# A change to a kernel

A Trainium2 kernel in raw Bass. Each change is traced through the code before it is run; then its result is given, and at the end why.

## The inputs

From the reference program:

~~~python
D_MODEL = 1024
BATCH = 1
SEQ = 512
DEPTH = 1
ATT_GROUPS = ((128, 1), (512, 4), (2048, 16))
ATT_HEADS_PER_GROUP = 4
ATT_HEADS = ATT_HEADS_PER_GROUP * len(ATT_GROUPS)
ATT_HEAD_DIM = 128
ATT_BLOCK = 128
ATT_W = ATT_HEADS * ATT_HEAD_DIM
ATT_OUT_W = ATT_HEADS_PER_GROUP * ATT_HEAD_DIM
RET_HEADS = 4
RET_QK_DIM = D_MODEL // RET_HEADS
RET_V_DIM = 2 * D_MODEL // RET_HEADS
RET_QK_W = RET_HEADS * RET_QK_DIM
RET_V_W = RET_HEADS * RET_V_DIM
RET_CHUNK = 128
D_FF = 4 * D_MODEL
IN_SPLITS = (ATT_W, ATT_W, ATT_W, RET_QK_W, RET_QK_W, RET_V_W, RET_V_W, D_MODEL, D_MODEL)
IN_W = sum(IN_SPLITS)
EPS = 1e-6
DEPTH_2 = 2
N_A_LAYERS = DEPTH_2 // 2
N_B_LAYERS = DEPTH_2 - N_A_LAYERS
EXPAND = 2
CONV_D = EXPAND * D_MODEL
CONV_WIDTH = 3
N_HEADS = 16
HEAD_DIM = D_MODEL // N_HEADS
N_KV_GROUPS = 4
HEADS_PER_GROUP = N_HEADS // N_KV_GROUPS
ATTN_D = N_HEADS * HEAD_DIM
KV_D = N_KV_GROUPS * HEAD_DIM
N_BRANCH = 3
N_KV_STREAMS = 6
ROT_DIM = HEAD_DIM // 4
N_LOCAL = 2
def setup_inputs(seed=0):
    out = dict(first_inputs(seed))
    for name, value in second_inputs(seed + 1).items():
        if name != "x":
            out[name + "_2"] = value
    return out
def setup_inputs(seed=0):
    import zlib
    import numpy as np
    out = dict(_drawn_inputs(seed))
    spreads = {}
    factors = {'norm1_g': 2.975,
     'q_norm_g': 8.0,
     'k_norm_g': 8.0,
     'ret_gn_g': 7.076,
     'ret_gn_b': 7.146,
     'norm2_g': 2.84,
     'a_norm_2': 21.392,
     'kv_norm_2': 64.0,
     'cmp_pos_k_2': 64.0,
     'cmp_w1_k_2': 27.696,
     'cmp_w2_k_2': 28.568,
     'cmp_pos_v_2': 124.109,
     'b_norm_2': 64.0,
     'final_norm_2': 162.093,
     'w_kv_2': 3.305,
     'cmp_w1_v_2': 8.0,
     'cmp_w2_v_2': 6.757,
     'b_w_in_2': 3.22,
     'b_w_out_2': 3.173}
    for name, (base, spread) in spreads.items():
        noise = np.random.default_rng([zlib.crc32(name.encode()), seed]).standard_normal(out[name].shape)
        drawn = base * np.exp(spread * noise) if base else spread * noise
        out[name] = jnp.asarray(drawn.astype(out[name].dtype))
    for name, factor in factors.items():
        out[name] = (out[name] * factor).astype(out[name].dtype)
    return out
~~~

## The kernel

This version passes the check below. Parts that the changes do not touch are left out, as marked.

~~~python
from contextlib import ExitStack
import numpy as np
import concourse.bass as bass
from concourse import mybir
F32 = mybir.dt.float32
F32R = mybir.dt.float32r
BF16 = mybir.dt.bfloat16
ALU = mybir.AluOpType
ACT = mybir.ActivationFunctionType
AX = mybir.AxisListType.X
S = 512
D = 1024
EPS = 1e-6
BIG = 1e30
NRAW = 3
NSPLIT = 2
TURN = (1, 4, 4)
ATT_SCALE = 128 ** -0.5
NSA_SCALE = 64 ** -0.5
VECS = {}
# ... lines 21 to 27 left out
def constants():
    f = np.float32
    i = np.arange(128)
    ident = np.eye(128, dtype=f)
    base = np.concatenate([ident, np.ones((128, 128), f)], 1)
    d = (i[:, None] - i[None, :]).astype(f)
    cur = np.where(d >= 0, d, f(BIG)).astype(f)
# ... lines 35 to 41 stand in the diff
        lg = np.log(f(1.0) - f(2.0) ** f(-5.0 - h)).astype(f)
        df = (q[None, :] - i[:, None]).astype(f)
        dec.append(np.where(df >= 0, np.exp(lg * np.maximum(df, 0)) / 16, 0).astype(f))
    dec = np.concatenate(dec, 1).astype(f)
    inv = (f(500000.0) ** (-np.arange(0, 16, 2, dtype=f) / f(16))).astype(f)
    ang = (np.arange(S, dtype=f)[None, :] * inv[:, None]).astype(f)
    cos, sin = np.ones((128, S), f), np.zeros((128, S), f)
    rot = np.zeros((128, 128), f)
# ... lines 50 to 60 left out
    for qb in range(4):
# ... lines 62 to 67 left out
class Op:
    def __init__(self, eng, fn, waits):
        self.eng, self.fn, self.waits, self.signals, self.where = eng, fn, waits, False, None
class Prog:
    def __init__(self, nc, ctx):
        self.nc, self.ctx = nc, ctx
        self.q = {e: [] for e in ("pe", "act", "dve", "pool", "sp")}
        self.sem = {e: ctx.enter_context(nc.semaphore(f"s_{e}")) for e in self.q}
# ... lines 76 to 85 left out
    def dma(self, eng, sem, out, in_, *waits):
        if sem not in self.dsem:
            self.dsem[sem] = [self.ctx.enter_context(self.nc.semaphore(f"d_{sem}")), 0]
        o = self.op(eng, lambda e: e.dma_start(out, in_), *waits)
        self.dsem[sem][1] += 16
        o.where = (*self.dsem[sem], 16)
        return o
    def last(self):
        return [self.q[e][-1] for e in ("pe", "act", "dve", "pool") if self.q[e]]
    def count(self):
        for e, ops in self.q.items():
            n = 0
            for o in ops:
                if o.where is None and o.signals:
                    n += 1
                    o.where = (self.sem[e], n, 1)
    def play(self, e, eng):
        seen = {}
        for o in self.q[e]:
            need = {}
            for w in o.waits:
                s, v, _ = w.where
# ... lines 108 to 113 left out
            if o.where is not None:
                ins.then_inc(o.where[0], o.where[2])
class Pool:
    def __init__(self, aps, free=()):
        self.items = [(ap, list(free)) for ap in aps]
    def take(self):
        assert self.items, "all in use"
        return self.items.pop(0)
    def give(self, ap, *ops):
        self.items.append((ap, list(ops)))
# ... lines 124 to 131 stand in the diff
def skew(gens):
    active = []
    for g in gens:
        started = [g] if next(g, g) is not g else []
        active = started + [a for a in active if next(a, a) is not a]
        yield
    while active:
        active = [a for a in active if next(a, a) is not a]
        yield
# ... lines 141 to 144 left out
def program(nc, ctx, a, out):
    P = Prog(nc, ctx)
    def sb(name, shape, dt=F32, c=ctx):
        return c.enter_context(nc.sbuf_tensor(name, shape, dt))
    banks = Pool([ctx.enter_context(nc.psum_tensor(f"bank{i}", [128, 512], F32)) for i in range(8)])
    def mm(o, pairs, *waits, start=True, stop=True):
        op = None
        for n, (l, r, *w) in enumerate(pairs):
            s0, s1 = start and n == 0, stop and n == len(pairs) - 1
            op = P.op("pe", lambda e, l=l, r=r, s0=s0, s1=s1: e.matmul(o, l, r, start=s0, stop=s1),
                      *(waits if n == 0 else ()), *w)
        return op
    def tp(o, i, *waits):
        return P.op("pe", lambda e: e.transpose(o, i, ident), *waits)
    def act(o, i, f, *waits, bias=None, scale=1.0, accum=None):
        kw = {} if bias is None else {"bias": bias}
        if accum is not None:
            kw["accum_out"] = accum
        return P.op("act", lambda e: e.activation(o, i, f, scale=scale, **kw), *waits)
    def cp(eng, o, i, *waits):
        if eng == "act":
            return P.op("act", lambda e: e.copy(o, i), *waits)
        return P.op(eng, lambda e: e.tensor_copy(o, i), *waits)
    def tt(o, x, y, op, *waits, eng="dve"):
        return P.op(eng, lambda e: e.tensor_tensor(o, x, y, op), *waits)
    def ts(o, x, s1, op0, s2, op1, *waits, eng="dve"):
        return P.op(eng, lambda e: e.tensor_scalar(o, x, s1, s2, op0, op1) if op1 is not None
                    else e.tensor_scalar(o, x, s1, None, op0), *waits)
    def stt(o, x, s, y, op0, op1, *waits):
        return P.op("dve", lambda e: e.scalar_tensor_tensor(out=o, in0=x, scalar=s, in1=y, op0=op0, op1=op1), *waits)
    def red(o, x, op, *waits):
        return P.op("dve", lambda e: e.tensor_reduce(o, x, AX, op), *waits)
    def recip(o, x, *waits):
        return P.op("dve", lambda e: e.reciprocal(o, x), *waits)
    def memset(ap, v, *waits):
        return P.op("dve", lambda e: e.memset(ap, v), *waits)
    base = sb("base", [128, 256])
    ident, ones = base[:, 0:128], base[:, 128:256]
    vec = sb("vec", [128, NVEC])
    eps = sb("eps", [128, 1])
    xT = sb("xT", [128, 8, S])
# ... lines 186 to 191 left out
    tmps = Pool([sb(f"tmp{i}", [128, S]) for i in range(6)])
    def v_(name, j=None):
        lo, hi = VECS[name]
# ... lines 195 to 197 left out
    plan = []
    def w_rows(w, r0, K, c0, C):
        return w[r0:r0 + K * 128, c0:c0 + C].rearrange("(k p) c -> p k c", p=128)
    def want(name, w, r0, K, c0, C):
        plan.append((name, K, C, [(lambda t, K=K, C=C: t[:, 0:K * C].rearrange("p (k c) -> p k c", k=K),
                                   w_rows(w, r0, K, c0, C))], True))
# ... lines 204 to 243 left out
    for n, part in enumerate(("ck", "cv", "ks", "vs", "kw", "vw")):
        want((part,), a["w_kv_2"], 0, 8, n * 256, 256)
    for part in "kv":
        for c in range(2):
            plan.append((("w1" + part, c), 8, 256,
                         [(lambda t: t[:, :].rearrange("p (l c) -> p l c", l=8),
                           w_rows(a[f"cmp_w1_{part}_2"], c * 1024, 8, 0, 256))], False))
# ... lines 251 to 259 stand in the diff
            want_q(p, c)
    for c in range(4):
        want(("nz", c), bw, 0, 8, 1072 + c * 256, 256)
    for c in range(4):
        want(("bo", c), a["b_w_out_2"], 0, 8, c * 256, 256)
    class Stream:
        def __init__(self):
# ... lines 267 to 273 stand in the diff
                n = self.loaded
                if n < len(plan) and (n < NRAW or n - NRAW in self.raw_free):
                    for dst, src in plan[n][3]:
                        self.load[n] = P.dma("sp", f"raw{n % NRAW}", dst(raw[n % NRAW]), src,
                                             self.raw_free.get(n - NRAW))
# ... lines 279 to 294 stand in the diff
            n = self.cur
            assert plan[n][0] == name, (plan[n][0], name)
            self.cur += 1
            self.pump()
            K = plan[n][1]
            if not plan[n][4]:
                return n, raw[n % NRAW][:, :].rearrange("p (l c) -> p l c", l=K), [self.load[n]]
            hi, lo, ready = self.parts[n]
            return (n, hi.rearrange("p (k c) -> p k c", k=K), lo.rearrange("p (k c) -> p k c", k=K), ready)
        def release(self, n, op):
            if plan[n][4]:
                self.done[n] = [op]
            else:
                self.raw_free[n] = [op]
            self.pump()
    ph = ExitStack()
    xn = sb("xn", [128, 4, D], F32, ph)
# ... lines 312 to 322 stand in the diff
                next(gen)
        except StopIteration as e:
            return e.value
    def col_parts(ch, c0, xs, bank, free):
        _, hi, lo, ready = ch
        for k, (h, l, rdy) in enumerate(xs):
            m = mm(bank[:, :], three(hi[:, k, c0:c0 + 128], lo[:, k, c0:c0 + 128], h, l, False, *rdy),
                   ready, free, start=(k == 0), stop=(k == len(xs) - 1))
            yield
        return m
    def row_parts(ch, C, xs, rows, o, free):
        _, hi, lo, ready = ch
        for k, (h, l, rdy) in enumerate(xs):
            m = mm(o, three(hi[:, k, 0:C], lo[:, k, 0:C], rows(h), rows(l), True, *rdy),
                   ready, free, start=(k == 0), stop=(k == len(xs) - 1))
# ... lines 338 to 342 left out
    def row_tile(*args):
        return finish(row_parts(*args))
# ... lines 345 to 348 left out
    x_ready = [None] * 8
    state = {"rs_free": None, "xs": None, "sq": None, "bank": None}
# ... lines 351 to 359 left out
    def square(k):
        add_square()
        t, tfree = tmps.take()
        state["sq"] = k, t, act(t[:, :], xT[:, k, :], ACT.Square, x_ready[k], tfree)
    def norm(gname, again=False):
        if not again:
            add_square()
            bank = state["bank"]
            sd = act(rs[:, :], bank[:, :], ACT.Sqrt, state["m"], ready_eps, state["rs_free"], bias=eps[:, 0:1],
                     scale=1.0 / D)
            banks.give(bank, sd)
            state["rs"] = recip(rs[:, :], rs[:, :], sd)
        free = [P.q["pe"][-1]]
        xs = []
        for k in range(8):
            t, tfree = tmps.take()
            n = stt(t[:, :], xT[:, k, :], v_(gname, k), rs[:, :], ALU.mult, ALU.mult,
                    x_ready[k], state["rs"], ready_vec, tfree)
            r = split_to(xh[:, k, :], xl[:, k, :], t[:, :], n, free)
            tmps.give(t, r[1], r[0])
            xs.append((xh[:, k, :], xl[:, k, :], r))
        state["rs_free"] = n
        state["xs"] = xs
    for k in range(8):
        bank, bfree = banks.take()
        for b in range(4):
# ... lines 386 to 392 stand in the diff
    top = ExitStack()
    oa = sb("oa", [128, 4, S], F32, top)
    yb = sb("yb", [128, 8, S], F32, top)
    mid = ExitStack()
    qk = Pool([sb(f"qk{i}", [128, S], F32, mid) for i in range(8)], fence)
    vN = Pool([sb(f"vN{i}", [128, 4, S], F32, mid) for i in range(2)], fence)
    oa_ready = [None] * 4
    def order(ap, R):
        return ap.rearrange("p (i r) -> p r i", r=R) if R > 1 else ap.rearrange("p (r i) -> p r i", r=1)
# ... lines 402 to 408 stand in the diff
        ptb = Pool([sb(f"pt{i}", [128, 7 * 128], F32, ph) for i in range(2)], fence)
        st = sb("st", [128, 4, 48], F32, ph)
        den, nmx, mx, rden = (st[:, i, :] for i in range(4))
        o_ready = {}
        den_ready = []
        def qk_tile(ch, c0, gname, head, R, give):
            bank, bfree = banks.take()
            m = yield from col_parts(ch, c0, state["xs"], bank, bfree)
            give.append(m)
            t, tfree = tmps.take()
# ... lines 419 to 425 left out
            o, ofree = qk.take()
# ... lines 427 to 431 left out
        def project_qk(g, c, got):
            before = None
            for part, gname in (("q", "q_norm_g"), ("k", "k_norm_g")):
                ch = W.get(part, g, c)
                for j in range(2):
                    got[part, j] = []
                    t = qk_tile(ch, j * 128, gname, g * 4 + c * 2 + j, TURN[g], got[part, j])
                    while next(t) != "next":
                        yield
                    if j == 1:
                        W.release(ch[0], got[part, j][0])
                    if before is not None:
                        run(before)
                    before = t
                    yield
            run(before)
        def project_v(name, g, rows, got):
            vv, vfree = vN.take()
            got["v"] = (vv, [], [])
            for c in range(2):
                ch = W.get(name, g, c)
                for b in range(4):
                    bank, bfree = banks.take()
                    m = yield from row_parts(ch, 256, state["xs"], rows(b), bank[:, 0:256], bfree)
                    if b == 3:
                        W.release(ch[0], m)
# ... lines 458 to 465 stand in the diff
            for name in ("rq", "rk"):
                ch = W.get(name, h)
                for j in range(2):
                    o, ofree = qk.take()
                    bank, bfree = banks.take()
                    m = yield from col_parts(ch, j * 128, state["xs"], bank, bfree)
                    if j == 1:
                        W.release(ch[0], m)
                    e = cp("act" if j else "dve", o[:, :], bank[:, :], m, ofree)
                    banks.give(bank, e)
                    got[name, j] = o, e
        def chain(*gens):
            for g in gens:
                yield from g
        def head(g, h, q, k, v):
            (qT, qr), (kT, kr), (vv, vr, v_used) = q, k, v
            R = TURN[g]
            H = g * 4 + h
# ... lines 484 to 486 left out
            last = []
# ... lines 488 to 514 left out
            for b in range(4):
                e = act(scv[:, b, :], scv[:, b, :], ACT.Exp, r2, bias=nmx[:, H * 4 + b:H * 4 + b + 1],
                        scale=ATT_SCALE, accum=den[:, H * 4 + b:H * 4 + b + 1])
# ... lines 518 to 522 left out
            ev = []
# ... lines 524 to 537 left out
            for b in range(4):
# ... lines 539 to 544 left out
                else:
                    ps = [(vv[:, b, hd], pt[:, b * 128:(b + 1) * 128])]
                m = mm(o, ps, ev, vr, bfree)
            ptb.give(pt, m)
            o_ready[H] = cp("act", order(og[H], R), blocks(bank[:, :], R), m, fence)
            banks.give(bank, o_ready[H])
# ... lines 551 to 613 stand in the diff
    fence = P.last()
    yb_ready = [None] * 8
    with ExitStack() as ph:
        dec = sb("dec", [128, S], F32, ph)
        dec_v = a["c_dec"].rearrange("p (h t) -> p h t", h=4)
        ready_dec = P.dma("act", "dec", dec[:, :], dec_v[:, 0, :], fence)
        sT = [sb(f"rsT{kb}", [128, S - 128 * kb], F32, ph) for kb in range(4)]
        oN = sb("roN", [128, 4, S], F32, ph)
# ... lines 622 to 624 left out
        free = {"s": fence, "o": fence, "or": fence}
        def gate_tiles(h, c, sils):
            ch = W.get("rg", h, c)
            for j in range(2):
                bank, bfree = banks.take()
                m = col_tile(ch, j * 128, state["xs"], bank, bfree)
                t, tfree = tmps.take()
# ... lines 632 to 635 left out
        for h in range(4):
            qT, kT = [ret["rq", j] for j in range(2)], [ret["rk", j] for j in range(2)]
            rv, vr, _ = ret["v"]
# ... lines 639 to 683 left out
            ret = {}
# ... lines 685 to 702 left out
    fence = P.last()
    def tiles(name, xs, nj, use, count):
        for c in range(count):
            ch = W.get(*name, c)
            for j in range(nj):
                bank, bfree = banks.take()
                m = col_tile(ch, j * 128, xs, bank, bfree)
                e = use(c * nj + j, bank, m)
                banks.give(bank, *e)
            W.release(ch[0], m)
    def add_x(f, bank, m):
        x_ready[f] = tt(xT[:, f, :], xT[:, f, :], bank[:, :], ALU.add, m, x_ready[f], x_free)
# ... lines 715 to 720 left out
        ys = []
# ... lines 722 to 744 left out
        fence = P.last()
# ... lines 746 to 748 left out
        x_free = state["rs_free"]
        squares = True
        tiles(("wo",), ys, 2, add_x, 4)
    top.close()
    fence = P.last()
    norm("norm2_g")
    with ExitStack() as ph:
# ... lines 756 to 758 left out
        for f in range(2):
# ... lines 760 to 769 left out
            x_free = state["rs_free"]
            squares = f == 1
            tiles(("down", f), hs, 1, add_x, 8)
            h_free = [P.q["pe"][-1]]
    fence = P.last()
    norm("a_norm_2")
    with ExitStack() as ph:
# ... lines 777 to 779 left out
        for t, _ in vps.items:
            memset(t[:, 0:2], 0.0, fence)
        zero = P.q["dve"][-1]
        ys = []
        kept = {}
        def use_c(f, bank, m):
            t, tfree = vps.take()
            kept[f] = (t, act(t[:, 2:], bank[:, :], ACT.Copy, m, tfree, zero))
            return [kept[f][1]]
        def use_u(f, bank, m):
            vp, r = kept[f]
            u = tt(vp[:, 2:], vp[:, 2:], bank[:, :], ALU.mult, m, r)
            t, tfree = tmps.take()
# ... lines 793 to 820 left out
        x_free = state["rs_free"]
        tiles(("ao",), ys, 1, add_x, 8)
    fence = P.last()
    norm("kv_norm_2")
    ph3 = ExitStack()
    oo = sb("oo", [128, 4, D], F32, ph3)
    nq = [sb(f"nq{p}", [128, 2, 4, S], F32, ph3) for p in range(2)]
    ph = ExitStack()
# ... lines 829 to 834 left out
    idb, cab = cb[:, 0:128], cb[:, 128:256]
    r1 = cp("dve", idb, ident, fence, ready_base)
    r2 = cp("dve", cab, causal, ready_cn)
    ready_cb = [r1, r2]
# ... lines 839 to 843 left out
    ksT = sb("ksT", [128, 2, 2, S], F32, ph)
    vsN = sb("vsN", [128, 2, 4, 256], F32, ph)
    gts = sb("gts", [128, 4, 16, 3], F32, ph)
    z1 = memset(vcB[:, :, :, :], 0.0, fence)
    z2 = memset(kcT[:, :, :], 0.0, fence)
    kc_ready, vc_ready, ks_ready, vs_ready = [], [], {}, {}
    ph2 = ExitStack()
    Ab = nq[0][:, 0, :, :].rearrange("p (a b) (c d) -> p a b c d", a=2, c=2)
    Fb = [nq[1][:, n, :, :].rearrange("p (a b) (c d) -> p a b c d", a=2, c=2) for n in range(2)]
    hid = sb("hid", [128, 2, 2, 2, 32], F32, ph2)
    ab_free, f_ready = fence, []
    for n, part in enumerate("kv"):
        ch = W.get("c" + part)
        ar = []
        pos = v_(f"cmp_pos_{part}_2")
        for p in range(2):
            bank, bfree = banks.take()
            m = col_tile(ch, p * 128, state["xs"], bank, bfree)
            for x in range(2):
                ar.append(tt(Ab[:, :, p, x, :].rearrange("p a (n r) -> p a n r", r=8),
                             bank[:, :].rearrange("p (n r a) -> p a n r", r=8, a=2),
                             pos[:, x * 16:x * 16 + 16].rearrange("p (r a) -> p a r", a=2).unsqueeze(2)
                             .broadcast_to([128, 2, 32, 8]), ALU.add, m, ab_free, ready_vec))
            banks.give(bank, ar[-1])
        W.release(ch[0], m)
# ... lines 869 to 874 stand in the diff
            ci, w, wr = W.get("w1" + part, c)
            for l8 in range(8):
                src = Fb[n][:, :, :, c, :].rearrange("p f g (n r) -> p (f g) n r", r=8)[:, :, c:c + 31, l8]
                for mt in range(2):
                    bank, bfree = acc[mt]
# ... lines 880 to 886 stand in the diff
                          bank[:, 0:124].rearrange("p (g n) -> p g n", g=4), ACT.Gelu_apprx_tanh, m, fence))
            banks.give(bank, hr[-1])
        bank, bfree = banks.take()
        if n == 0:
# ... lines 891 to 896 stand in the diff
            for p in range(2):
                for f in range(2):
                    g = p * 2 + f
                    for j in range(4):
                        m = mm(bank[32 * j:32 * j + 32, g * 64:(g + 1) * 64],
                               [(hid[:, mt, f, p, :], w2[:, 1, mt, :]) for mt in range(2)], hr, ready_w2, bfree)
            for j in range(4):
                vc_ready.append(cp("dve", vcB[32 * j:32 * j + 32, :, j, :],
                                   bank[32 * j:32 * j + 32, 0:256].rearrange("p (g d) -> p g d", g=4), m, z1))
            banks.give(bank, *vc_ready)
    def rope(dst, bank, m, keep_to, *free):
# ... lines 908 to 911 left out
        t, tfree = tmps.take()
# ... lines 913 to 918 left out
    for n, (pk, pv) in enumerate((("ks", "vs"), ("kw", "vw"))):
        ch = W.get(pk)
        for p in range(2):
            bank, bfree = banks.take()
            m = col_tile(ch, p * 128, state["xs"], bank, bfree)
            if p == 1:
                W.release(ch[0], m)
            t, tfree = tmps.take()
            _, ks_ready[n, p] = rope(ksT[:, n, p, :], bank, m, t[:, :], tfree, fence)
            tmps.give(t, ks_ready[n, p], P.q["pe"][-1])
        ch = W.get(pv)
        for b in range(4):
            bank, bfree = banks.take()
            m = row_tile(ch, 256, state["xs"], lambda ap, b=b: ap[:, b * 128:(b + 1) * 128], bank[:, 0:256], bfree)
# ... lines 933 to 943 stand in the diff
        bank, bfree = banks.take()
        m = row_tile(ch, 48, state["xs"], lambda ap, b=b: ap[:, b * 128:(b + 1) * 128], bank[:, 0:48], bfree)
# ... lines 946 to 951 stand in the diff
    pP = tmps
    pT = Pool([sb(f"nT{i}", [128, S], F32, ph4) for i in range(3)], fence2)
    small = Pool([sb(f"sl{i}", [128, 64], F32, ph4) for i in range(2)], fence2)
    q_ready = {}
    def queries(p):
        for c in range(2):
            ch = W.get("nq", p, c)
# ... lines 959 to 965 left out
    def compressed(p, qb):
        sl = slice(qb * 128, qb * 128 + 128)
        s, sfree = cs.take()
        w, wfree = small.take()
# ... lines 970 to 992 left out
        bank, bfree = banks.take()
# ... lines 994 to 997 left out
        e = cp("act", t[:, 0:256], bank[:, 0:256], m, t2free)
        banks.give(bank, e)
        yield
        bank, bfree = banks.take()
        for f in range(2):
            m = mm(bank[:, f * 256:f * 256 + 256],
                   [(t[:, f * 128:f * 128 + 128], vcB[:, p * 2 + f, :, :].rearrange("p j d -> p (j d)"))],
                   e, vc_ready, z1, bfree)
# ... lines 1006 to 1049 stand in the diff
        w, ob, done = box["w"], box["o"], box["done"]
        m = [x for d in done for x in d]
        rc = recip(w[:, 0:16], w[:, 32:48], m)
# ... lines 1053 to 1059 stand in the diff
                   w[:, 16 + n * 8:24 + n * 8].unsqueeze(2).broadcast_to([128, 8, 64]), ALU.mult, rw, tfree)
            banks.give(ob[n][0], u)
            last = tt(os_, os_, t[:, :].rearrange("p (h d) -> p h d", h=8), ALU.add, u, last)
            tmps.give(t, last)
        o_done[p, qb] = last
        small.give(w, u)
    def items(p):
# ... lines 1067 to 1076 stand in the diff
        for c in range(4):
            ch = W.get("nz", c)
            for j in range(2):
                f = c * 2 + j
                bank, bfree = banks.take()
                m = yield from col_parts(ch, j * 128, state["xs"], bank, bfree)
                if j == 1:
                    W.release(ch[0], m)
                z_ready[f] = act(nq[0][:, f // 4, f % 4, :], bank[:, :], ACT.Silu, m, free)
                banks.give(bank, z_ready[f])
# ... lines 1087 to 1095 stand in the diff
        next(both)
# ... lines 1097 to 1108 stand in the diff
        b2, b2free = banks.take()
        for qb in range(4):
            m2 = tp(b2[:, qb * 128:(qb + 1) * 128], oo[:, qb, f * 128:(f + 1) * 128], o_done[f // 4, qb], b2free)
        u = tt(t[:, :], b2[:, :], nq[0][:, f // 4, f % 4, :], ALU.mult, m2, z_ready[f], tfree)
        banks.give(b2, u)
# ... lines 1114 to 1149 stand in the diff
    @block.sync
    def _(e):
        P.play("sp", e)
    @block.scalar
    def _(e):
        P.play("act", e)
    @block.vector
    def _(e):
        P.play("dve", e)
    @block.gpsimd
    def _(e):
        P.play("pool", e)
    @block.tensor
    def _(e):
# ... lines 1164 to 1194 left out
~~~

## The check

Each version is built for the chip and then run in the instruction-level simulator with its race detector on. The run must end, and the outputs must be finite and agree with the reference within bounds. A version can fail by a data race, a semaphore race, a deadlock, NaN or inf, wrong values, a read of memory that it has not written, or a refusal by the build. The simulator fills memory that was never written with NaN and refuses most reads of bytes that still belong to an earlier tile. The race detector takes semaphore waits and drains, with what follows from them, as order. Queue order serves between TensorE's matmuls and transposes, except in the row-tile case below; on another engine it does not order a compute instruction's write after an earlier compute instruction's read, whatever the distance. It also counts as data races, when nothing orders them, two engines on one PSUM bank and 32-partition quadrant, reads included; two matmuls from different row tiles of one tiling mode into one bank and quadrant; and two Pool instructions in which different Q7 cores both read or both write the same 16 partitions, the cores being counted from each operand's start partition. A wait on an engine's compute instruction covers its earlier compute instructions. Most reads of SBUF or PSUM bytes last written under another tensor's name are refused, padding included.

## Change 1, to the kernel above

~~~diff
--- before.py
+++ after.py
@@ -35,7 +35,15 @@
     prev = np.where(d <= 0, d + 128, f(BIG)).astype(f)
     none = np.full((128, 128), BIG, f)
     d2 = np.where((d >= 0) & (i[:, None] % 4 == i[None, :] % 4), d * 4, f(BIG)).astype(f)
-    dist = np.concatenate([none, cur, prev, cur, prev, cur, np.where(d >= 0, d * 4, f(BIG)).astype(f), d2], 1).astype(f)
+    pick = np.zeros((128, 3, 4, 4), f)
+    spread = np.zeros((128, 4, 128), f)
+    for h in range(4):
+        spread[h, h] = 1
+        for g in range(3):
+            for b in range(4):
+                pick[(g * 4 + h) * 4 + b, g, b, h] = 1
+    pick, spread = pick.reshape(128, 48), spread.reshape(128, 512)
+    dist = np.concatenate([none, cur, prev, cur, prev, cur, np.where(d >= 0, d * 4, f(BIG)).astype(f), d2, pick, spread], 1).astype(f)
     dec = []
     q = np.arange(S)
     for h in range(4):
@@ -124,8 +132,8 @@
 def run(gen):
     for _ in gen:
         pass
-def weave(main, fill, n):
-    for _ in main:
+def weave(main, fill):
+    for n in main:
         for _ in range(n):
             next(fill, None)
     run(fill)
@@ -251,9 +259,8 @@
     bw = a["b_w_in_2"]
     def want_q(p, c):
         plan.append((("nq", p, c), 8, 256,
-                     [(lambda t, i=i, f=f: t[:, :].rearrange("p (k i f c) -> p k i f c", k=8, i=2, f=2)[:, :, i, f, :],
-                       w_rows(bw, 0, 8, p * 512 + f * 256 + c * 128 + i * 64, 64))
-                      for i in range(2) for f in range(2)], True))
+                     [(lambda t, f=f: t[:, :].rearrange("p (k f c) -> p k f c", k=8, f=2)[:, :, f, :],
+                       w_rows(bw, 0, 8, p * 512 + f * 256 + c * 128, 128)) for f in range(2)], "heads"))
     want(("gate",), bw, 0, 8, 1024, 48)
     for p in range(2):
         for c in range(2):
@@ -267,7 +274,7 @@
             self.loaded, self.split, self.cur = 0, 0, 0
             self.load, self.parts, self.raw_free, self.done = {}, {}, {}, {}
             self.order = [n for n, p in enumerate(plan) if p[4]]
-        def pump(self):
+        def pump(self, split=True):
             moved = True
             while moved:
                 moved = False
@@ -279,16 +286,22 @@
                     self.loaded += 1
                     moved = True
                 j = self.split
-                if j < len(self.order) and self.order[j] in self.load and (
+                if split and j < len(self.order) and self.order[j] in self.load and (
                         j < NSPLIT or self.order[j - NSPLIT] in self.done):
                     n = self.order[j]
                     m = plan[n][1] * plan[n][2]
                     free = self.done.get(self.order[j - NSPLIT]) if j >= NSPLIT else None
                     r, hi, lo = raw[n % NRAW][:, 0:m], wh[j % NSPLIT][:, 0:m], wl[j % NSPLIT][:, 0:m]
-                    h = cp("act", hi, r, self.load[n], free)
-                    l = tt(lo, r, hi, ALU.subtract, h, free)
-                    self.parts[n] = (hi, lo, [h, l])
-                    self.raw_free[n] = [l]
+                    if plan[n][4] == "heads":
+                        cut = [(r.rearrange("p (k f i c) -> p i k f c", k=8, f=2, i=2)[:, i],
+                                *(t.rearrange("p (k i f c) -> p i k f c", k=8, f=2, i=2)[:, i] for t in (hi, lo)))
+                               for i in range(2)]
+                    else:
+                        cut = [(r, hi, lo)]
+                    hs = [cp("act", t, x, self.load[n], free) for x, t, _ in cut]
+                    ls = [tt(u, x, t, ALU.subtract, hs, free) for x, t, u in cut]
+                    self.parts[n] = (hi, lo, hs + ls)
+                    self.raw_free[n] = [ls[-1]]
                     self.split += 1
                     moved = True
         def get(self, *name):
@@ -312,11 +325,13 @@
     ld = [P.dma("sp", f"x{b}", xn[:, b, :], a["x"][0, b * 128:(b + 1) * 128, :]) for b in range(4)]
     ready_vec = P.dma("sp", "vec", vec[:, :], a["vecs"])
     W = Stream()
-    W.pump()
+    W.pump(split=False)
     def three(h, l, xh_, xl_, flip=False, *w):
         if flip:
             return [(xh_, h, *w), (xh_, l), (xl_, h)]
         return [(h, xh_, *w), (h, xl_), (l, xh_)]
+    def natural(b):
+        return lambda ap: ap[:, b * 128:(b + 1) * 128]
     def finish(gen):
         try:
             while True:
@@ -386,7 +401,9 @@
             t = tp(bank[:, b * 128:(b + 1) * 128], xn[:, b, k * 128:(k + 1) * 128], ld[b], bfree, ready_base)
         x_ready[k] = cp("dve", xT[:, k, :], bank[:, :], t)
         banks.give(bank, x_ready[k])
+    for k in range(8):
         square(k)
+    W.pump()
     norm("norm1_g")
     ph.close()
     fence = P.last()
@@ -402,7 +419,10 @@
     def blocks(ap, R):
         return ap.rearrange("p (r i) -> p r i", r=R)
     with ExitStack() as ph:
-        dist = sb("dist", [128, 1024], F32, ph)
+        dist = sb("dist", [128, 1584], F32, ph)
+        pick = dist[0:48, 1024:1072].rearrange("p (g b h) -> p g b h", g=3, b=4)
+        spread = dist[0:4, 1072:1584].rearrange("p (h d) -> p h d", h=4)
+        lseT = sb("lseT", [48, 128], F32, ph)
         ready_dist = P.dma("act", "dist", dist[:, :], a["c_dist"], fence)
         og = [oa[:, i, :] for i in range(4)] + [yb[:, i, :] for i in range(8)]
         pbuf = Pool([sb(f"pb{i}", [128, 2 * S], F32, ph) for i in range(2)], fence)
@@ -458,8 +478,6 @@
                     e = cp("act" if b % 2 else "dve", vv[:, b, c * 256:(c + 1) * 256], bank[:, 0:256], m, vfree)
                     banks.give(bank, e)
                     got["v"][1].append(e)
-        def natural(b):
-            return lambda ap: ap[:, b * 128:(b + 1) * 128]
         def turned(b):
             return lambda ap: ap.rearrange("p (i r) -> p r i", r=4)[:, b, :]
         def project_ret_qk(h, got):
@@ -551,63 +569,76 @@
             qk.give(qT, m)
             qk.give(kT, m)
             v_used.append(m)
-        lse = []
-        def mix(h):
-            ls = []
+        def mixes():
+            ln = act(rden, den, ACT.Ln, den_ready, o_ready[11], P.q["dve"][-1])
+            lse = tt(mx, rden, nmx, ALU.subtract, ln)
+            yield 6
+            bank, bfree = banks.take()
+            m = tp(bank[0:48, 0:128], mx, lse, bfree)
+            lt = cp("act", lseT[:, :], bank[0:48, 0:128], m, fence)
+            banks.give(bank, lt)
+            yield 4
             L = []
             for g in range(3):
-                H = g * 4 + h
-                dg, dfree = pbuf.take()
-                x = tt(dg[:, 0:512].rearrange("p (b k) -> p b k", b=4),
-                       ident.unsqueeze(1).broadcast_to([128, 4, 128]),
-                       mx[:, H * 4:H * 4 + 4].unsqueeze(2).broadcast_to([128, 4, 128]), ALU.mult, lse, dfree)
                 bank, bfree = banks.take()
-                m = mm(bank[:, :], [(ones, dg[:, 0:512])], x, bfree)
-                pbuf.give(dg, m)
+                for b in range(4):
+                    m = mm(order(bank[0:4, :], TURN[g])[:, b, :] if g else bank[0:4, b * 128:(b + 1) * 128],
+                           [(pick[:, g, b, :], lseT[:, :])], lt, ready_dist, bfree)
+                L.append((bank, m))
+            M, mfree = tmps.take()
+            u = cp("act", M[0:4, :], L[0][0][0:4, :], L[0][1], mfree)
+            for g in (1, 2):
+                u = tt(M[0:4, :], M[0:4, :], L[g][0][0:4, :], ALU.max, L[g][1], u)
+            es, er = [], []
+            for g in range(3):
                 t, tfree = tmps.take()
-                e = cp("act", order(t[:, :], TURN[g]), blocks(bank[:, :], TURN[g]), m, tfree)
-                banks.give(bank, e)
-                ls.append(e)
-                L.append(t)
-            yield
-            M, mfree = tmps.take()
-            u = tt(M[:, :], L[0][:, :], L[1][:, :], ALU.max, ls, mfree)
-            u = tt(M[:, :], M[:, :], L[2][:, :], ALU.max, u)
-            es = []
-            for g in range(3):
-                w = tt(L[g][:, :], L[g][:, :], M[:, :], ALU.subtract, u)
-                es.append(act(L[g][:, :], L[g][:, :], ACT.Exp, w))
-            z = tt(M[:, :], L[0][:, :], L[1][:, :], ALU.add, es, w)
-            z = tt(M[:, :], M[:, :], L[2][:, :], ALU.add, z)
-            z = recip(M[:, :], M[:, :], z)
-            ws = []
-            for g in range(3):
-                o = og[g * 4 + h]
-                ws.append(tt(L[g][:, :], L[g][:, :], o, ALU.mult, z, o_ready[g * 4 + h]))
-            w = tt(L[0][:, :], L[0][:, :], L[1][:, :], ALU.add, ws)
-            w = tt(L[0][:, :], L[0][:, :], L[2][:, :], ALU.add, w)
-            oa_ready[h] = tt(oa[:, h, :], L[0][:, :], M[:, :], ALU.mult, w)
-            for t in L + [M]:
-                tmps.give(t, oa_ready[h])
-        def mixes():
-            ln = act(rden, den, ACT.Ln, den_ready, o_ready[11], P.q["dve"][-1])
-            lse.append(tt(mx, rden, nmx, ALU.subtract, ln))
+                w = tt(t[0:4, :], L[g][0][0:4, :], M[0:4, :], ALU.subtract, u, tfree)
+                banks.give(L[g][0], w)
+                er.append(act(t[0:4, :], t[0:4, :], ACT.Exp, w))
+                es.append(t)
+            z = tt(M[0:4, :], es[0][0:4, :], es[1][0:4, :], ALU.add, er, w)
+            z = tt(M[0:4, :], M[0:4, :], es[2][0:4, :], ALU.add, z)
+            z = recip(M[0:4, :], M[0:4, :], z)
+            al = [tt(t[0:4, :], t[0:4, :], M[0:4, :], ALU.mult, z) for t in es]
+            yield 18
             for h in range(4):
-                yield from mix(h)
-                yield
-        def heads(g, c, got):
-            yield from skew(head(g, c * 2 + j, got["q", j][1], got["k", j][1], got["v"]) for j in range(2))
+                ws = []
+                for g in range(3):
+                    o = og[g * 4 + h]
+                    bank, bfree = banks.take()
+                    m = mm(bank[:, :], [(spread[:, h, :], es[g][0:4, :])], al, ready_dist, bfree)
+                    ws.append(tt(o, o, bank[:, :], ALU.mult, m, o_ready[g * 4 + h]))
+                    banks.give(bank, ws[-1])
+                w = tt(og[h], og[h], og[4 + h], ALU.add, ws)
+                oa_ready[h] = tt(og[h], og[h], og[8 + h], ALU.add, w)
+                yield 4
+            for t in es + [M]:
+                tmps.give(t, m, *al)
+        def heads(g, c, got, n):
+            a0, a1 = (head(g, c * 2 + j, got["q", j][1], got["k", j][1], got["v"]) for j in range(2))
+            yield n[0]
+            next(a0)
+            yield n[1]
+            next(a1)
+            yield n[2]
+            next(a0)
+            yield n[3]
+            next(a1)
+            run(a0)
+            yield n[4]
+            run(a1)
         got, ret = {}, {}
         run(chain(project_v("v", 0, natural, got), project_qk(0, 0, got)))
         for g in range(3):
             more = {"v": got["v"]}
-            weave(heads(g, 0, got), project_qk(g, 1, more), 9)
+            weave(heads(g, 0, got, (8, 2, 9, 6, 5)), project_qk(g, 1, more))
             got = {}
             if g < 2:
-                weave(heads(g, 1, more), chain(project_v("v", g + 1, turned, got), project_qk(g + 1, 0, got)), 16)
+                weave(heads(g, 1, more, (10, 4, 14, 10, 8)),
+                      chain(project_v("v", g + 1, turned, got), project_qk(g + 1, 0, got)))
             else:
-                weave(chain(heads(g, 1, more), mixes()),
-                      chain(project_ret_qk(0, ret), project_v("rv", 0, natural, ret)), 8)
+                weave(chain(heads(g, 1, more, (8, 2, 9, 6, 5)), mixes()),
+                      chain(project_ret_qk(0, ret), project_v("rv", 0, natural, ret)))
             if g < 2:
                 vN.give(more["v"][0], *more["v"][2])
         vN.give(more["v"][0], *more["v"][2])
@@ -869,6 +900,7 @@
         f_ready.append([P.dma("act", f"fb{n}{f}{x}", Fb[n][64 * x:64 * x + 64, f, :, :, :],
                               Ab[64 * f:64 * f + 64, x, :, :, :], ar, fence) for f in range(2) for x in range(2)])
         ab_free = f_ready[-1]
+    hid_free = [fence]
     def compress(n, part):
         acc = [banks.take() for _ in range(2)]
         for c in range(2):
@@ -880,7 +912,8 @@
                     m = mm(bank[:, 0:124].rearrange("p (g n) -> p g n", g=4), [(w[:, l8, mt * 128:(mt + 1) * 128], src)],
                            f_ready[n], wr, bfree, start=(c == 0 and l8 == 0), stop=(c == 1 and l8 == 7))
             W.release(ci, m)
-        hr = [memset(hid[:, :, :, :, 31:32], 0.0, P.q["pe"][-1], fence)]
+        yield
+        hr = [memset(hid[:, :, :, :, 31:32], 0.0, hid_free[0], fence)]
         for mt in range(2):
             bank, _ = acc[mt]
             hr.append(act(hid[:, mt, :, :, 0:31].rearrange("p f g n -> p (f g) n"),
@@ -891,6 +924,7 @@
             for f in range(2):
                 m = mm(bank[64 * f:64 * f + 64, 0:62].rearrange("p (g n) -> p g n", g=2),
                        [(w2[:, 0, mt, :], hid[:, mt, f, :, 0:31]) for mt in range(2)], hr, ready_w2, bfree)
+            hid_free[0] = [m]
             kc_ready.append(cp("dve", kcT[:, :, 0:31], bank[:, 0:62].rearrange("p (g n) -> p g n", g=2), m, z2))
             banks.give(bank, kc_ready[-1])
         else:
@@ -933,11 +967,10 @@
             vs_ready[n, b] = cp("act" if b % 2 else "dve", vsN[:, n, b, :], bank[:, 0:256], m, fence)
             banks.give(bank, vs_ready[n, b])
         W.release(ch[0], m)
-    compress(0, "k")
-    compress(1, "v")
-    ph2.close()
-    fence2 = P.last()
     norm("b_norm_2", again=True)
+    blocks_k, blocks_v = compress(0, "k"), compress(1, "v")
+    next(blocks_k)
+    next(blocks_v)
     ch = W.get("gate")
     g_ready = []
     for b in range(4):
@@ -946,6 +979,10 @@
         g_ready.append(act(gts[:, b, :, :].rearrange("p h c -> p (h c)"), bank[:, 0:48], ACT.Sigmoid, m, fence))
         banks.give(bank, g_ready[-1])
     W.release(ch[0], m)
+    run(blocks_k)
+    run(blocks_v)
+    ph2.close()
+    fence2 = P.last()
     o_done = {}
     ph4 = ExitStack()
     cs = Pool([sb(f"cs{i}", [128, 256], F32, ph4) for i in range(2)], fence2)
@@ -1006,44 +1043,51 @@
         pT.give(t, m)
         o_done[p, qb] = cp("act", oo[:, qb, p * 512:(p + 1) * 512], bank[:, :], m, fence2)
         banks.give(bank, o_done[p, qb])
-    def branch(p, qb, n, f, i, box):
+    turn = [0]
+    def branch(p, qb, f, subs, box):
         sl = slice(qb * 128, qb * 128 + 128)
-        x = 4 * f + i
         N = (qb + 1) * 128
         hf = slice(64 * f, 64 * f + 64)
+        ns = len(subs)
         bank, bfree = banks.take()
-        mm(bank[:, 0:N], [(nq[p][hf, 1, i, sl], ksT[hf, n, p, 0:N])], q_ready[p, i], ks_ready[n, p], bfree, stop=False)
-        m = mm(bank[:, N - 128:N], [(idb, cab)], ready_cb, start=False)
-        c = n * 8 + x
+        for j, (i, n) in enumerate(subs):
+            mm(bank[:, j * N:(j + 1) * N], [(nq[p][hf, 1, i, sl], ksT[hf, n, p, 0:N])], q_ready[p, i], ks_ready[n, p],
+               bfree, stop=False)
+            m = mm(bank[:, (j + 1) * N - 128:(j + 1) * N], [(idb, cab)], ready_cb, start=False)
         if "w" not in box:
             box["w"], box["wfree"] = small.take()
             box["done"], box["o"] = [], {}
         w, wfree = box["w"], box["wfree"]
-        r = red(w[:, c:c + 1], bank[:, 0:N], ALU.max, m, wfree)
-        r = ts(w[:, 16 + c:17 + c], w[:, c:c + 1], -NSA_SCALE, ALU.mult, None, None, r)
+        c = 2 * (4 * f + subs[0][0]) + subs[0][1]
+        r = red(w[:, c:c + ns], bank[:, 0:ns * N].rearrange("p (s k) -> p s k", s=ns), ALU.max, m, wfree)
+        r = ts(w[:, 16 + c:16 + c + ns], w[:, c:c + ns], -NSA_SCALE, ALU.mult, None, None, r)
         s, sfree = pP.take()
-        e = act(s[:, 0:N], bank[:, 0:N], ACT.Exp, r, sfree, bias=w[:, 16 + c:17 + c], scale=NSA_SCALE,
-                accum=w[:, 32 + c:33 + c])
+        for j in range(ns):
+            e = act(s[:, j * N:(j + 1) * N], bank[:, j * N:(j + 1) * N], ACT.Exp, r, sfree,
+                    bias=w[:, 16 + c + j:17 + c + j], scale=NSA_SCALE, accum=w[:, 32 + c + j:33 + c + j])
         banks.give(bank, e)
         yield
         yield
         bank, bfree = banks.take()
-        for k in range(qb + 1):
+        for k in range(ns * (qb + 1)):
             m = tp(bank[:, k * 128:(k + 1) * 128], s[:, k * 128:(k + 1) * 128], e, bfree)
         pP.give(s, m)
         t, tfree = pT.take()
-        ev = cp("dve" if n else "act", t[:, 0:N], bank[:, 0:N], m, tfree)
+        turn[0] += 1
+        ev = cp("dve" if turn[0] % 2 else "act", t[:, 0:ns * N], bank[:, 0:ns * N], m, tfree)
         banks.give(bank, ev)
         yield
         g = p * 2 + f
-        if n not in box["o"]:
-            box["o"][n] = banks.take()
-        obank, ofree = box["o"][n]
-        m = mm(obank[:, x * 64:x * 64 + 64],
-               [(t[:, k * 128:(k + 1) * 128], vsN[:, n, k, g * 64:(g + 1) * 64], vs_ready[n, k]) for k in range(qb + 1)],
-               ev, ofree)
+        for j, (i, n) in enumerate(subs):
+            x = 4 * f + i
+            if n not in box["o"]:
+                box["o"][n] = banks.take()
+            obank, ofree = box["o"][n]
+            m = mm(obank[:, x * 64:x * 64 + 64],
+                   [(t[:, j * N + k * 128:j * N + (k + 1) * 128], vsN[:, n, k, g * 64:(g + 1) * 64], vs_ready[n, k])
+                    for k in range(qb + 1)], ev, ofree)
+            box["done"].append((m, e))
         pT.give(t, m)
-        box["done"].append((m, e))
         if len(box["done"]) == 16:
             gather(p, qb, box)
     def gather(p, qb, box):
@@ -1053,7 +1097,7 @@
         os_ = oo[:, qb, p * 512:(p + 1) * 512].rearrange("p (h d) -> p h d", h=8)
         last = o_done[p, qb]
         for n in range(2):
-            rw = tt(w[:, 16 + n * 8:24 + n * 8], w[:, n * 8:n * 8 + 8], gts[:, qb, p * 8:p * 8 + 8, 1 + n], ALU.mult,
+            rw = tt(w[:, 16 + n * 8:24 + n * 8], w[:, 0:16].rearrange("p (h n) -> p n h", n=2)[:, n, :], gts[:, qb, p * 8:p * 8 + 8, 1 + n], ALU.mult,
                     rc, g_ready[qb])
             t, tfree = tmps.take()
             u = tt(t[:, :].rearrange("p (h d) -> p h d", h=8), ob[n][0][:, :].rearrange("p (h d) -> p h d", h=8),
@@ -1067,10 +1111,11 @@
         for qb in range(4):
             box = {}
             yield compressed(p, qb)
+            ns = (4, 2, 1, 1)[qb]
             for f in range(2):
-                for i in range(4):
-                    for n in range(2):
-                        yield branch(p, qb, n, f, i, box)
+                todo = [(i, n) for i in range(4) for n in range(2)]
+                for j in range(0, 8, ns):
+                    yield branch(p, qb, f, todo[j:j + ns], box)
     z_ready = {}
     def z_tiles():
         free = [P.q["pe"][-1]]
@@ -1087,9 +1132,9 @@
     run(queries(0))
     both = skew(x for p in range(2) for x in items(p))
     fill = queries(1)
-    for n in range(68):
+    for n in range(48):
         next(both)
-        if n % 2:
+        if n % 3 != 2:
             next(fill, None)
     run(fill)
     for n in range(4):
@@ -1097,12 +1142,26 @@
     fill = z_tiles()
     for _ in both:
         next(fill, None)
-    run(fill)
     ph4.close()
     ph.close()
     fence3 = P.last()
     yh = sb("nyh", [128, 8, S], F32R, ph3)
     yl = sb("nyl", [128, 8, S], F32R, ph3)
+    fg = sb("fg", [128, D], F32, ph3)
+    ss = sb("ss", [128, 4, 8], F32, ph3)
+    ready_fg = P.dma("act", "fg", fg[:, :], a["final_norm_2"].partition_broadcast(128), fence3)
+    xo = nq[1][:, :, :, :].rearrange("p a b c -> p (a b c)").rearrange("p (b d) -> p b d", b=4)
+    xo_ready = []
+    for b in range(4):
+        for c in range(2):
+            bank, bfree = banks.take()
+            for j in range(4):
+                k = c * 4 + j
+                m = tp(bank[:, j * 128:(j + 1) * 128], xT[:, k, b * 128:(b + 1) * 128], x_ready[k], bfree)
+            xo_ready.append(cp("act", xo[:, b, c * 512:(c + 1) * 512], bank[:, :], m, fence3))
+            banks.give(bank, xo_ready[-1])
+            next(fill, None)
+    run(fill)
     ys = []
     for f in range(8):
         t, tfree = tmps.take()
@@ -1114,36 +1173,26 @@
         r = split_to(yh[:, f, :], yl[:, f, :], t[:, :], u, fence3)
         tmps.give(t, *r)
         ys.append((yh[:, f, :], yl[:, f, :], r))
-    x_free = state["rs_free"]
-    squares = False
-    tiles(("bo",), ys, 2, add_x, 4)
-    fence4 = P.last()
+    stores = []
+    for c in range(4):
+        ch = W.get("bo", c)
+        for b in range(4):
+            bank, bfree = banks.take()
+            m = row_tile(ch, 256, ys, natural(b), bank[:, 0:256], bfree)
+            o = xo[:, b, c * 256:(c + 1) * 256]
+            u = tt(o, o, bank[:, 0:256], ALU.add, m, xo_ready)
+            banks.give(bank, u)
+            t, tfree = tmps.take()
+            e = act(t[:, 0:256], o, ACT.Square, u, tfree, accum=ss[:, b, c:c + 1])
+            tmps.give(t, e)
+            if c == 3:
+                r = red(ss[:, b, 4:5], ss[:, b, 0:4], ALU.add, e)
+                r = act(ss[:, b, 5:6], ss[:, b, 4:5], ACT.Sqrt, r, bias=eps[:, 0:1], scale=1.0 / D)
+                r = recip(ss[:, b, 6:7], ss[:, b, 5:6], r)
+                r = stt(xo[:, b, :], xo[:, b, :], ss[:, b, 6:7], fg[:, :], ALU.mult, ALU.mult, r, ready_fg)
+                stores.append(P.dma("sp", f"out{b}", out[0, b * 128:(b + 1) * 128, :], xo[:, b, :], r))
+        W.release(ch[0], m)
     ph3.close()
-    with ExitStack() as ph:
-        xo = sb("xo", [128, 4, D], F32, ph)
-        fg = sb("fg", [128, D], F32, ph)
-        ss = sb("ss", [128, 16], F32, ph)
-        ready_fg = P.dma("act", "fg", fg[:, :], a["final_norm_2"].partition_broadcast(128), fence4)
-        stores = []
-        for b in range(4):
-            ev = []
-            for c in range(2):
-                bank, bfree = banks.take()
-                for j in range(4):
-                    k = c * 4 + j
-                    m = tp(bank[:, j * 128:(j + 1) * 128], xT[:, k, b * 128:(b + 1) * 128], x_ready[k], bfree)
-                t, tfree = tmps.take()
-                e0 = act(t[:, :], bank[:, :], ACT.Square, m, tfree, fence4, accum=ss[:, b * 4 + c:b * 4 + c + 1])
-                tmps.give(t, e0)
-                e = tt(xo[:, b, c * 512:(c + 1) * 512], bank[:, :], fg[:, c * 512:(c + 1) * 512], ALU.mult,
-                       e0, fence4, ready_fg)
-                banks.give(bank, e)
-                ev += [e0, e]
-            u = tt(ss[:, b * 4 + 2:b * 4 + 3], ss[:, b * 4:b * 4 + 1], ss[:, b * 4 + 1:b * 4 + 2], ALU.add, ev)
-            u = act(ss[:, b * 4 + 3:b * 4 + 4], ss[:, b * 4 + 2:b * 4 + 3], ACT.Sqrt, u, bias=eps[:, 0:1], scale=1.0 / D)
-            u = recip(ss[:, b * 4 + 2:b * 4 + 3], ss[:, b * 4 + 3:b * 4 + 4], u)
-            u = ts(xo[:, b, :], xo[:, b, :], ss[:, b * 4 + 2:b * 4 + 3], ALU.mult, None, None, u)
-            stores.append(P.dma("sp", f"out{b}", out[0, b * 128:(b + 1) * 128, :], xo[:, b, :], u))
     P.op("sp", lambda e: e.nop(), *stores)
     P.count()
     block = ctx.enter_context(nc.Block())
~~~

### Trace

Step 1. The hunks, in order.
- `constants`: `dist` gains `pick` (48 columns) and `spread` (512 columns).
- `weave`: the fill count now comes from the values that `main` yields.
- `want_q`: two DMAs of 128 columns replace four of 64; the plan flag becomes `"heads"`.
- `pump`: gains `split`; the head reordering moves into the hi/lo split on `raw`, `wh`, `wl`.
- Startup: `W.pump(split=False)`, `natural` hoisted, and the squares run after all transposes.
- Attention: `dist` [128,1584], new `lseT` [48,128], rewritten `mixes`, new `heads`.
- `compress`: becomes a generator with one yield; `hid_free` is added; it is split around the gate projection and placed after `norm("b_norm_2")`.
- `branch`/`gather`/`items`: up to four (i, n) pairs share one bank; the columns of `w` are reordered.
- Tail: `xo` on `nq[1]`, `fg` and `ss` in `ph3`, row-wise output projection and final norm.

Step 2. Constants. The old part is 8·128 = 1024 columns, so `pick` is 1024:1072 and `spread` 1072:1584, as sliced. Row (g·4+h)·4+b of `pick` selects column H·4+b of `mx`, which is how `den` is indexed (`H * 4 + b`). `spread[h, h] = 1` makes row h broadcast itself to 128 outputs. The values agree.

Step 3. `want_q` and the split. DMA f fills `[:, k, f, 0:128]`, where the 128 columns are i·64+c. The cut reads `(k f i c)` and writes `(k i f c)`, the old layout. Both copies write their halves, and both `ls` wait on `hs`. `raw_free[n] = [ls[-1]]` is the last DVE op and follows both ScalarE reads through its wait. The two DMAs total 32 on the raw semaphore, and the stored load is the second, whose cumulative value covers both. Sound.

Step 4. `mixes`. `tp(bank[0:48, 0:128], mx, lse, bfree)` gives 48 rows, and ScalarE copies them to `lseT`. For g=1, b=2 the output is `order(bank[0:4,:],4)[:,2,:]`, columns 2, 6, 10 and so on. Each matmul has start set; the Trainium skill's PSUM page says that this clears written bits and not data, so blocks already finished keep their values. Three banks are held, and `M` plus `es` hold four of six tmps, as `L` plus `M` did before.
Does the ScalarE read of bank L[0] precede reuse? `u` chains through the copy, `w` waits `u`, and the bank is given with `w`. Each max and subtract takes one PSUM input. The second write of `M` waits `w`. `es` goes back with `m`, the last PE reader. Closed.

Step 5. `heads`. The call order a0, a1, a0, a1, a0, a1 is the skewed order, with the fill counts now given by `n`. Whether `head` yields exactly twice, and how many banks it holds across a yield, lies in left-out lines.

Step 6. `compress`, by hand. The call order is `next(blocks_k)`, `next(blocks_v)`, the gate loop, `run(blocks_k)`, `run(blocks_v)`. Weights come as w1k 0,1, then w1v 0,1, then gate, which is the plan order. Banks: two accumulators each, four in all, and gate takes one at a time. That fits.
The PE queue is therefore: k accumulation (its `m` is call it mk), v accumulation (mv), gate matmuls, k's w2 matmuls (m2k), v's w2 matmuls.

Step 7. Is the single `hid` buffer safe between k and v? It is `[128, 2, 2, 2, 32]`, indexed by mt, f, g, n, with no part index, so both parts use the same bytes. The k part's w2 matmuls read `hid[:, mt, f, :, 0:31]`, waiting on `hr`; then `hid_free[0] = [m]` records m2k.
The v part resumes with `memset(hid[:, :, :, :, 31:32], 0.0, hid_free[0], fence)`. That DVE op waits for m2k, but touches column 31 alone.
The next ops are the two ScalarE Gelu writes of `hid[:, mt, :, :, 0:31]`, with waits `m, fence`. Here `m` is the generator's local, still mv. mv was issued before the gate matmuls and before m2k, so a wait on it says nothing about m2k. `fence` is older still.

Step 8. Does anything else order those writes after m2k? The Gelu does not name `hr[0]`, so the memset's wait does not reach ScalarE. On the ScalarE queue the v Gelu for mt=0 comes directly after the k Gelu for mt=1: k's resumed part makes a DVE memset, two Gelus, PE matmuls and a DVE copy into `kcT`, and calls neither `W.get` nor `W.release`, so no split work with waits is inserted. The preceding ScalarE ops (gate sigmoids, k Gelus) all come before m2k, which itself waits for the k Gelus.
The architecture page of the Trainium skill says that engines run in parallel and meet only through semaphores. So the read by m2k on TensorE and the write by v's Gelu on ScalarE are unordered on the same `hid` bytes. In the earlier form v's accumulation was issued after m2k, so its `m` covered m2k; moving v's accumulation before the yield took that away. The left-out `P.op` is seen only to take explicit waits.

Step 9. Is the race certain? m2k waits for both k Gelus and then runs several matmuls over `hid`; v's first Gelu is ready as soon as the k Gelus have issued, since mv is long complete. No wait separates them on any schedule.

Step 10. The rest, briefly. `norm("b_norm_2")` rewrites `xh`/`xl` after the last PE op, and `compress` reads `Fb`, not `xs`. In `branch`, qb=0 gives ns=4, N=128, filling 512 columns; qb=1 gives 2·256; qb=2 and 3 one each. A start for sub j+1 clears bits only after sub j has had both its matmuls. Column c = 2x+n matches the `(h n)` reading in `gather`. Items per p are 5+9+17+17 = 48, the loop count, so `queries(1)` ends before p=1 begins.

Step 11. Tail. `xo` copies wait `fence3`, taken after all branch work on `nq[1]`. The remaining z tiles write `nq[0]`. `red` over `ss[:, b, 0:4]` waits the last Square, and four accumulators have been written by then. `yh`, `yl`, `fg` and `ss` have no printed total; nothing printed shows an overflow.

Step 12. Weighing. The `hid` write-after-read between k's w2 matmuls and v's Gelu is present on every schedule and comes before anything doubtful in the tail. Wrong values could follow from it, but the race detector would meet the unordered pair first. The forecast is a data race on `hid`; the residual doubt is the unseen `P.op` and the unseen head generator.

Verdict before the run: it fails with a data race (chance of passing: 4 in 100).

### Result

The version failed with a data race.

~~~text
RaceCondition: Single-core race (core 0)
WRITE(hid) without proper synchronization with prior op WRITE(hid) which is Activation instruction #602, but this WRITE is only synchronized with Activation instructions through #593.
Prior Instruction I-1676 : ACT Activation out=[dt.float32@hid_set:[[256, 128], [32, 4], [1, 31]]] in=[dt.float32@bank3_set:[[512, 128], [1, 124]], 0, 1, 0] func=ActivationFunctionType.Gelu_apprx_tanh  update:S[s_act]++1
Current Instruction I-1678 : ACT Activation out=[dt.float32@hid_set:[[256, 128], [32, 4], [1, 31]]] in=[dt.float32@bank5_set:[[512, 128], [1, 124]], 0, 1, 0] func=ActivationFunctionType.Gelu_apprx_tanh  update:S[s_act]++1
~~~

## Trying a fix

Steps 7 and 8 found this. I-1676 (bank3, #602) is the k part's Gelu and I-1678 (bank5) the v part's, on the same `hid` bytes, synchronized only through #593. The v Gelus must wait for k's w2 matmuls, which themselves wait for k's Gelus.

~~~diff
--- before.py
+++ after.py
@@ -918,5 +918,5 @@
             bank, _ = acc[mt]
             hr.append(act(hid[:, mt, :, :, 0:31].rearrange("p f g n -> p (f g) n"),
-                          bank[:, 0:124].rearrange("p (g n) -> p g n", g=4), ACT.Gelu_apprx_tanh, m, fence))
+                          bank[:, 0:124].rearrange("p (g n) -> p g n", g=4), ACT.Gelu_apprx_tanh, m, hid_free[0], fence))
             banks.give(bank, hr[-1])
         bank, bfree = banks.take()
~~~

For v, `hid_free[0]` holds k's last w2 matmul; its wait covers the earlier ones, and through `hr` both k Gelus, so the read and the reported write are both ordered. For k it is only `fence`. No cycle arises, since k's matmuls precede v's resumed part and need nothing from it. No space or bank is added. The residual risk is a later fault in the joined branches or the new tail that this race hid; their printed waits look closed. Chance of passing: 85 in 100.

The patched version passed the check.

The pass confirms that the added wait orders the writes of `hid`; the patched version was not run on a chip. The patch cures the fault for the check and also orders k's w2 reads before v's Gelus. It gives up only the overlap of those, which one `hid` buffer does not allow. "Steps 7 and 8 found this": they found the missing wait, with the w2 read as the pair. The message prints no offsets, so which Gelus it names is likely, not shown.

## Why change 1 failed

The deciding rule comes from the check's text and the message: semaphore waits, with what follows from them, give order, and ScalarE queue order did not count for this pair. In the earlier kernel v's accumulation was issued after k's w2 matmuls, which wait on `hr`, so v's `m` covered both those matmuls and k's Gelus.

On a chip. This kernel was not run on a chip.

The trace in hindsight. Steps 7 and 8 decided it: v's Gelus wait on an `m` from before the yield, and the memset's wait does not reach them. The missing wait is the reported one, but the pair differs. Step 12 is false in "the race detector would meet the unordered pair first", said of the w2 read against v's Gelu: the message names two ScalarE writes of `hid`. Step 8 dealt with those writes only as neighbours on the queue and did not ask whether that order counts. Step 4 miscounts in "The second write of `M` waits `w`": the copy and two max writes come first, so the add that waits `w` is the fourth write; its order is sound all the same. The recount 5+9+17+17 = 48 holds. Step 5 rested on the left-out body of `head`, step 8 partly on the left-out `P.op`; the pass of the patched version shows no fault there in the simulator. No second fault was named.

To carry over, for the check. When a producer is issued earlier so that two parts sharing one buffer are interleaved, check that every writer of that buffer, on each engine, is still ordered after the other part's last use, by its own waits or an explicit drain, by what follows from them, or by queue order where the check accepts it. A wait on its own earlier matmul may no longer cover that use.
